# A change to a kernel

A Trainium2 kernel in raw Bass for eight cores. Each change is traced through the code before it is run; then its result is given, and at the end why.

## The inputs

From the reference program:

~~~python
D_MODEL = 1024
BATCH = 8
SEQ = 2048
DEPTH = 1
DEC_BATCH = 128
DEC_SEQ = 8
PAST_LEN = 16384
POOL_WINDOWS = (2, 4, 8, 16)
N_POOL_GROUPS = len(POOL_WINDOWS)
POOL_GROUP = D_MODEL // 8
D_POOL = N_POOL_GROUPS * POOL_GROUP
POOL_BUF = max(POOL_WINDOWS) - 1
HEAD_DIM = 128
D_HGRN = D_MODEL
N_HEADS = D_HGRN // HEAD_DIM
CHUNK = 64
D_FF = ((8 * D_MODEL // 3 + 255) // 256) * 256
D_IN = D_POOL + 4 * D_HGRN + 2 * D_MODEL
ALPHA = (2.0 * DEPTH) ** 0.25
BETA = (8.0 * DEPTH) ** -0.25
LN_EPS = 1e-5
RMS_EPS = 1e-6
def setup_inputs(seed: int = 0) -> dict:
    key = jax.random.key(seed)
    ks = jax.random.split(key, 24)
    nrm = lambda k, shape, s: jax.random.normal(k, shape, jnp.float32) * s
    Dl = DEPTH
    return {
        "x_prompt": nrm(ks[0], (BATCH, SEQ, D_MODEL), 1.0),
        "x_sample": nrm(ks[1], (DEC_BATCH, DEC_SEQ, D_MODEL), 1.0),
        "state_pool": nrm(ks[2], (Dl, DEC_BATCH, POOL_BUF, D_POOL), 1.0),
        "state_hgrn": nrm(ks[3], (Dl, DEC_BATCH, N_HEADS, HEAD_DIM, HEAD_DIM), 0.5),
        "c_prompt": nrm(ks[4], (BATCH, D_MODEL), 1.0),
        "c_sample": nrm(ks[5], (DEC_BATCH, D_MODEL), 1.0),
        "w_ada": nrm(ks[6], (Dl, D_MODEL, 6 * D_MODEL), 0.5 * D_MODEL ** -0.5),
        "b_ada": nrm(ks[7], (Dl, 6 * D_MODEL), 0.01),
        "w_in": nrm(ks[8], (Dl, D_MODEL, D_IN), D_MODEL ** -0.5),
        "w_pool_grp": nrm(ks[9], (Dl, N_POOL_GROUPS, POOL_GROUP, POOL_GROUP), POOL_GROUP ** -0.5),
        "pool_scale": 1.0 + nrm(ks[10], (Dl, D_POOL), 0.1),
        "lb_logits": nrm(ks[11], (Dl + 1, D_HGRN), 0.1),
        "hgrn_norm_w": 1.0 + nrm(ks[12], (Dl, D_HGRN), 0.1),
        "w_a": nrm(ks[13], (Dl, D_POOL, D_MODEL), BETA * D_POOL ** -0.5),
        "w_b": nrm(ks[14], (Dl, D_HGRN, D_MODEL), BETA * D_HGRN ** -0.5),
        "w_out": nrm(ks[15], (Dl, D_MODEL, D_MODEL), BETA * D_MODEL ** -0.5),
        "ln1_g": 1.0 + nrm(ks[16], (Dl, D_MODEL), 0.1),
        "ln1_b": nrm(ks[17], (Dl, D_MODEL), 0.01),
        "w_gate": nrm(ks[18], (Dl, D_MODEL, D_FF), D_MODEL ** -0.5),
        "w_up": nrm(ks[19], (Dl, D_MODEL, D_FF), D_MODEL ** -0.5),
        "w_down": nrm(ks[20], (Dl, D_FF, D_MODEL), BETA * D_FF ** -0.5),
        "ln2_g": 1.0 + nrm(ks[21], (Dl, D_MODEL), 0.1),
        "ln2_b": nrm(ks[22], (Dl, D_MODEL), 0.01),
    }
~~~

## The kernel

This version passes the check below. Parts that the changes do not touch are left out, as marked.

~~~python
import numpy as np
from contextlib import ExitStack
import concourse.bass as bass
import concourse.mybir as mybir
from concourse.bass_utils import run_bass_kernel_spmd
F32 = mybir.dt.float32
BF16 = mybir.dt.bfloat16
I32 = mybir.dt.int32
AF = mybir.ActivationFunctionType
ALU = mybir.AluOpType
ALPHA = 2.0 ** 0.25
LN_EPS = 1e-5
EPS2 = LN_EPS / (ALPHA * ALPHA)
RMS_EPS = 1e-6
NCORE = 8
NT = 2176
NWB = 6
# ... lines 18 to 23 stand in the diff
    dout = lambda n, s: nc.dram_tensor(n, list(s), F32, kind="ExternalOutput").ap()
    d_xT = din("xT", [128, 8, NT])
    d_cT = din("cT", [128, 8, 17])
    d_badaT = din("badaT", [128, 48])
    d_wada = din("wada", [24, 128, 2048])
    d_win = din("win", [18, 128, 2048])
    d_wpg = din("wpg", [128, 512])
    d_wma = din("wma", [8, 128, 1536])
    d_wmb = din("wmb", [8, 128, 2048])
    d_wo = din("wo", [4, 128, 2048])
    d_wgu = din("wgu", [22, 128, 2048])
    d_wd = din("wd", [16, 128, 1408])
    d_small = din("small", [128, 64])
    d_consts = din("consts", [128, NCONS])
    d_spT = din("spT", [128, 4, 16, 15])
    d_shg = din("shg", [16, 8, 128, 128])
    o_yT = dout("yT", [128, 8, NT])
    o_zpp = dout("zpp", [128, 4, 15])
    o_zps = dout("zps", [128, 4, 16, 15])
    o_nhp = dout("nhp", [8, 128, 128])
    o_nhs = dout("nhs", [16, 8, 128, 128])
    d_x1 = nc.dram_tensor("x1s", [128, 8, NT], F32, kind="Internal").ap()
    es = ExitStack()
    with es:
        ARENA_F = 53200
        arena = es.enter_context(nc.sbuf_tensor("arena", [128, ARENA_F], F32))
# ... lines 50 to 59 left out
        v3 = lambda a, n0: a.rearrange("p (a b) -> p a b", a=n0)
# ... lines 61 to 69 left out
        MODT = v3(carve(48 * 17, F32), 48)
# ... lines 71 to 73 left out
        LNC = carve(64, F32)
# ... lines 75 to 81 left out
        UT = v3(carve(8 * NT, BF16), 8)
        HT = UT
# ... lines 84 to 114 left out
        XIN = [v3(carve_at(yhg_off + i * 16384, 4096, F32), 8) for i in range(2)]
# ... lines 116 to 135 left out
        XR = [v3(carve_at(yhg_off, 4096, F32), 8), v3(carve_at(yhg_off + 16384, 4096, F32), 8), v3(carve_at(g_off, 4096, F32), 8)]
        RBQ = [carve_at(x2_off + 12288 + i * 1024, 512, BF16) for i in range(8)]
        TS1 = carve_at(x2_off + 12288 + 8192, 1024, F32)
        late_off = yhg_off + 64 * 1024
        AT, S_off = [], late_off + 12 * 1024
        for u in range(22):
            row = []
            for ti in range(4):
# ... lines 144 to 151 left out
                row.append(carve_at(off, 512, BF16))
            row.append(carve_at(S_off + u * 256, 128, BF16))
            AT.append(row)
# ... lines 155 to 161 left out
        XD = [carve_at(wbf_off, 4096, F32), carve_at(wbf_off + 16384, 4096, F32)]
        XD += [carve_at(yhg_off + i * 16384, 4096 if i < 2 else 1024, F32) for i in range(3)]
        XD = [v3(a, 8) for a in XD]
# ... lines 165 to 178 left out
        mrow8 = lambda pk: MODT[:, pk:pk + 8, 1:17].unsqueeze(3).to_broadcast([128, 8, 16, 8])
        x8 = lambda a: a.rearrange("p k (a b) -> p k a b", a=16)
        units, UI = [], {}
        def unit(kind, i, src, nel):
            UI[(kind, i)] = len(units)
            units.append((src, nel))
# ... lines 185 to 198 left out
        for u in range(22):
            unit("gu", u, d_wgu[u], 2048)
# ... lines 201 to 206 left out
        for w in range(NU):
            sl = w % NSTG if w < wd0 else w % 2
            cnt[sl] = cnt.get(sl, 0) + 1
            stg_slot.append(sl)
            stg_cnt.append(cnt[sl])
            last_in.append(prev.get(sl))
            prev[sl] = w
        wslot = lambda w: WBF[w % NWB] if w < wd0 else WD[w - wd0]
        HJ = [(h, t) for h in range(8) for t in range(5)]
# ... lines 216 to 218 left out
        for i in range(NJ):
            KV0.append(a)
            ST0.append(b)
            SB0.append(c)
            NP.append(d)
# ... lines 224 to 227 left out
        KV0.append(a)
        ST0.append(b)
        SB0.append(c)
        NP.append(d)
        prevP = lambda i: i - 1 if HJ[i][1] else None
        RO, RI, RC = [], {}, []
        def ring(kind, i, sem, v):
            RI[(kind, i)] = len(RO)
            RO.append((kind, i))
            RC.append((sem, v))
# ... lines 238 to 257 left out
        for i in range(24):
            freed[UI[("ada", i)]] = ("mod", i + 1)
        for h in range(8):
            freed[UI[("q", h)]] = ("pg", 5 * h + 5)
            freed[UI[("v", h)]] = ("pv", 5 * h + 5)
        for i in range(2):
            freed[UI[("pool", i)]] = ("z", 10 * (i + 1))
        HQ = [("b", j, ti) for j in range(2) for ti in range(5)] + [("a", j, ti) for j in range(2) for ti in range(5)]
        HQ += [(ab, j, ti) for j in range(2, 7) for ti in range(5) for ab in "ab"]
        HQ += [(ab, 7, ti) for ab in "ba" for ti in range(5)]
        HX = {key: x for x, key in enumerate(HQ)}
        HPAIR = [[(0, 1), (2, 7)][x % 2] for x in range(10)] + [[(0, 1), (2, 3), (4, 5), (6, 7)][x % 4] for x in range(10, 80)]
        for x, (ab, j, ti) in enumerate(HQ):
            freed[UI[("m" + ab, j)]] = ("mg", 2 * x + 2)
        zb = [("z", q) for q in range(8)] + [("h", 0), ("z", 8), ("z", 9), ("z", 10), ("h", 1), ("z", 11), ("z", 12), ("h", 2), ("z", 13)]
        zb += [("z", 14), ("z", 15), ("h", 3), ("z", 16), ("h", 4), ("z", 17), ("h", 5), ("z", 18), ("z", 19)] + [("h", x) for x in range(6, 10)]
        ZB, ypos = [], {zb.index(("z", min(19, y + 4 + y // 10))): y for y in range(13)}
        ypos.update({zb.index(("z", 19)): 13, zb.index(("h", 6)): 14, zb.index(("h", 7)): 16, zb.index(("h", 8)): 17, zb.index(("h", 9)): 19})
        yn = 0
        for k, st in enumerate(zb):
            ZB.append(st)
            while k in ypos and yn <= ypos[k]:
                ZB.append(("y", yn))
                yn += 1
        assert yn == 20
# ... lines 283 to 292 stand in the diff
        FO += [(u, ti) for u in range(4, 22) for ti in range(5)]
        FSET += [f % 4 for f in range(NEARLY, 110)]
        FPREV, before = [], {}
        for f in range(110):
            FPREV.append(before.get(FSET[f]))
            before[FSET[f]] = f
            freed[UI[("gu", FO[f][0])]] = ("ff", 2 * f + 2)
        names = ["cst", "sml", "ctl", "bad", "wpl", "setup", "sct", "wpgc", "co", "mod", "modt", "modx", "cast", "xi0", "xi1", "u", "us",
                 "pf", "pq", "pg", "pv", "ktt", "att", "kv", "po", "rs", "rb",
                 "th", "fa", "qs", "kc", "sg", "os", "vt", "sb", "s0b", "np",
                 "pp", "rr", "rp", "kt", "qd", "qx", "am", "st", "sa", "t1", "nv", "y", "rsc",
                 "q2", "vx", "s0p", "s0l", "s0s", "nps",
                 "z", "zc", "za", "mt", "yp", "ypa", "zs", "zsl0", "zsl1", "zsl2", "zsl3", "zpo", "zso", "dv",
                 "mg", "ta", "tm", "mrg", "out", "xo", "rbq", "lns", "lnv", "lnc", "lnb", "lnm", "lnx", "ht", "xa", "xsp",
                 "xr0", "xr1", "xr2", "ff", "fs", "at", "dn", "xd", "xl0", "xl1", "xl2", "xl3", "xl4", "yl", "yst"]
        names += ["stg%d" % i for i in range(NSTG)]
        s = {n: es.enter_context(nc.semaphore(n)) for n in names}
        LAGS = {0: (3, 6, 4, 7), 1: (1, 3, 2, 4)}
# ... lines 311 to 330 stand in the diff
        def _(e):
            def unit_ready(w):
                e.wait_ge(s["cast"], w + 1)
            def rbank(kind, i):
                idx = RI[(kind, i)]
                if idx >= NRING:
                    sem, v = RC[idx - NRING]
                    e.wait_ge(s[sem], v)
                return PS[idx % NRING]
            def mm8(out, wv, col, act, c0, n, sem, kc=8):
                for k in range(kc):
                    i = e.matmul(out, lhsT=wv[:, k, col:col + 128], rhs=act[:, k, c0:c0 + n], start=k == 0, stop=k == kc - 1)
                i.then_inc(sem, 1)
            def mods(i):
                w = UI[("ada", i)]
                unit_ready(w)
                wv = v3(wslot(w), 8)
                bk = rbank("mod", i)
                for jj in range(2):
                    for k in range(8):
                        m = e.matmul(bk[:, jj * 17:(jj + 1) * 17], lhsT=wv[:, k, jj * 128:(jj + 1) * 128], rhs=SCT[:, k, :], start=k == 0, stop=k == 7)
                m.then_inc(s["mod"], 1)
            def scores(i):
                h, t = HJ[i]
                nt = TILES[t][1] // 128
# ... lines 356 to 361 left out
                for ti in range(nt):
# ... lines 363 to 367 left out
                for ti in range(nt):
# ... lines 369 to 390 left out
            def outs(i):
                h, t = HJ[i]
                nt = TILES[t][1] // 128
# ... lines 394 to 397 left out
                if t < 4:
                    e.wait_ge(s["sb"], SB0[i] + 2)
                    for ti in range(nt):
# ... lines 401 to 414 left out
            def sums(i):
                nt = TILES[HJ[i][1]][1] // 128
# ... lines 417 to 419 left out
                for ti in range(nt):
                    m = e.matmul(PS[4][:, 256 + ti:257 + ti], lhsT=OSQ[:, ti * 128:(ti + 1) * 128], rhs=ONESB[:, 0:1], start=True, stop=True)
                m.then_inc(s["rs"], 1)
            def spread(i):
                h, t = HJ[i]
                nt = TILES[t][1] // 128
                bk = rbank("rb", i)
                e.wait_ge(s["nv"], 15 * (h + 1))
                for ti in range(nt):
# ... lines 429 to 495 left out
                    for ti in range(n // 128):
                        for k in range(8):
                            m = e.matmul(bk[:, ti * 128:(ti + 1) * 128], lhsT=UT[:, k, c0 + ti * 128:c0 + (ti + 1) * 128], rhs=vo[:, k, 0:128], start=k == 0, stop=k == 7)
                    m.then_inc(s["pv"], 1)
                if 0 <= it - 2 < NJ:
                    sums(it - 2)
                if 0 <= it - LAGY < NJ:
                    spread(it - LAGY)
                if i < NJ and t == 4:
                    mods(8 + 2 * h)
                    mods(9 + 2 * h)
                if NJ + 2 <= it < NJ + 2 + NZD:
                    pool_in(it - NJ - 2)
            e.wait_ge(s["modt"], 24)
            for kind, x in ZB:
                if kind == "z" and x >= NZD:
                    pool_in(x)
                elif kind == "y":
                    pool_out(x)
                elif kind == "h":
                    if x == 0:
                        e.wait_ge(s["y"], NJ)
                    half(x)
            e.wait_ge(s["za"], 20)
            e.wait_ge(s["ypa"], 20)
            for x in range(10, 80):
# ... lines 522 to 528 stand in the diff
                    if k == 0 and c:
                        e.wait_ge(s["lnv"], c)
                    for z_ in range(2):
                        e.wait_ge(s["rbq"], 2 * m + 1 + z_)
                        for tt in range(nt):
                            i = e.matmul(PS[4][:, 4 * z_ + tt:4 * z_ + tt + 1], lhsT=ring_[2 * (m % 4) + z_][:, tt * 128:(tt + 1) * 128], rhs=ONESB[:, 0:1], start=k == 0 and z_ == 0 and tt == 0, stop=k == 7 and z_ == 1 and tt == nt - 1)
                    i.then_inc(s["lns"], 1)
                else:
                    e.wait_ge(s["lnc"], c + 1)
                    if c:
                        e.wait_ge(s["lnx"], 4 * c)
                    for z_ in range(2):
                        for tt in range(nt):
                            for q in range(3):
                                i = e.matmul(PS[6 + z_][:, tt * 128:(tt + 1) * 128], lhsT=SPL[:, q, 4 * z_ + tt:4 * z_ + tt + 1].to_broadcast([128, 128]), rhs=IDB, start=q == 0, stop=q == 2)
                        i.then_inc(s["lnb"], 1)
            def gate_up(f):
                u, ti = FO[f]
                c0, n = TILES[ti]
                unit_ready(UI[("gu", u)])
# ... lines 549 to 555 stand in the diff
                mm8(PS[b0 + 1][:, :n], v3(wv[:, 1024:2048], 8), 0, HT, c0, n, s["ff"])
            e.wait_ge(s["mrg"], 40)
# ... lines 558 to 564 stand in the diff
                        e.wait_ge(s["xo"], o - 1)
                    mm8(PS[o % 2][:, :n], v3(wslot(UI[("wo", j // 2)]), 8), (j % 2) * 128, MRG, c0, n, s["out"])
                for part in steps.get(o, []):
                    ln_part(0, part)
                if o == 40:
                    e.wait_ge(s["xo"], 40)
                for f in FSTEP.get(o, []):
                    gate_up(f)
            e.wait_ge(s["lnx"], 20)
            for f in range(NEARLY, 110):
                gate_up(f)
            e.wait_ge(s["at"], 110)
            steps = ln_steps(1, "pair")
            for d in range(max(steps) + 1):
                if d < 40:
                    ti, j = d // 8, d % 8
                    c0, n = TILES[ti]
                    unit_ready(UI[("wd", 2 * j + 1)])
                    if d >= 4:
                        e.wait_ge(s["xd"], d - 3)
                    for kc in range(22):
                        wv = v3(WD[2 * j + kc // 11], 11)
                        i = e.matmul(PS[d % 4][:, :n], lhsT=wv[:, kc % 11, :], rhs=AT[kc][ti], start=kc == 0, stop=kc == 21)
                    i.then_inc(s["dn"], 1)
                for part in steps.get(d, []):
                    ln_part(1, part)
        @block.scalar
        def _(e):
# ... lines 593 to 605 left out
            def copy_kt(i):
                nt = TILES[HJ[i][1]][1] // 128
# ... lines 608 to 611 left out
                e.activation(out=KTT[:, :nt, :], in_=pkb[:, :nt, :], func=AF.Copy).then_inc(s["kc"], 1)
# ... lines 613 to 711 left out
                e.wait_ge(s["yp"], y + 1)
                e.activation(out=YPOOL[:, g, c0:c0 + n], in_=PS[3 + y % 2][:, :n], func=AF.Identity, scale=PSC[:, g:g + 1]).then_inc(s["ypa"], 1)
            def half(x):
                n = TILES[HQ[x][2]][1]
                e.wait_ge(s["mg"], 2 * x + 2)
                if x >= 4:
                    e.wait_ge(s["tm"], x - 3)
                e.activation(out=TA[x % 4][:, :n], in_=PS[HPAIR[x][1]][:, :n], func=AF.Tanh, scale=0.5).then_inc(s["ta"], 1)
            e.wait_ge(s["os"], NJ)
            for k, (kind, x) in enumerate(ZB):
                if kind == "z":
                    pool_evict(x)
                    if x in (2, 4, 6):
                        cast_to(UI[("mb", 0)] + x // 2 - 1)
                elif kind == "y":
                    pool_scale(x)
                else:
                    half(x)
            for x in range(10, 80):
                half(x)
                ab, j, ti = HQ[x]
                if x in (11, 13):
                    cast_to(UI[("ma", 2)] + (x == 13))
                if 2 <= j < 7 and ab == "a" and ti in (1, 3):
                    cast_to(UI[("ma" if ti == 1 else "mb", j + 1)])
                if j == 7 and (ab, ti) in (("b", 2), ("a", 0)):
# ... lines 738 to 749 stand in the diff
                    e.activation(out=ring_[2 * (m % 4) + 1][:, :n], in_=X[:, k, :n], func=AF.Square).then_inc(s["rbq"], 1)
                    return
                e.wait_ge(s["lnx"], 4 * c + k + 1)
                for kk in (2 * k, 2 * k + 1):
                    if which:
                        e.activation(out=X[:, kk, :n], in_=X[:, kk, :n], func=AF.Identity, scale=LG2[:, kk:kk + 1], bias=LB2[:, kk:kk + 1]).then_inc(s["yl"], 1)
                    elif ti < 4:
                        e.activation(out=HT[:, kk, TILES[ti][0]:TILES[ti][0] + n], in_=X[:, kk, :n], func=AF.Identity, scale=GS[:, kk:kk + 1], bias=BS[:, kk:kk + 1]).then_inc(s["ht"], 1)
            def gate(f):
                n = TILES[FO[f][1]][1]
                e.wait_ge(s["ff"], 2 * f + 1)
                if f >= 2:
                    e.wait_ge(s["at"], f - 1)
                e.activation(out=TF[f % 2][:, :n], in_=PS[2 * FSET[f]][:, :n], func=AF.Silu).then_inc(s["fs"], 1)
            e.wait_ge(s["mrg"], 40)
            e.wait_ge(s["modx"], 6)
            steps = ln_steps(0, "act")
            for o in range(51):
                for part in steps.get(o, []):
                    ln_part(0, part)
                if o in (2, 4):
                    cast_to(UI[("gu", o // 2 - 1)])
                if o == 39:
                    cast_to(UI[("gu", 3)])
                if o in (41, 43):
                    cast_to(UI[("gu", o // 2 - 16)])
                for f in FSTEP.get(o, []):
                    gate(f)
            for f in range(NEARLY, 110):
                gate(f)
                if FO[f][1] == 2:
                    u = FO[f][0]
                    cast_to(UI[("gu", u + 4)] if u < 18 else UI[("wd", u - 18)])
            e.wait_ge(s["at"], 110)
# ... lines 784 to 790 left out
        def _(e):
            TT = lambda out, in0, in1, op: e.tensor_tensor(out=out, in0=in0, in1=in1, op=op)
# ... lines 793 to 798 left out
            def seq(i):
                i.then_inc(s["dv"], 1)
                nseq[0] += 1
            def seq_wait():
                e.wait_ge(s["dv"], nseq[0])
            def mods(i):
                e.wait_ge(s["mod"], i + 1)
                TT(MODT[:, 2 * i:2 * i + 2, :], v3(PS[RI[("mod", i)] % NRING][:, 0:34], 2), BADAT[:, 2 * i:2 * i + 2].unsqueeze(2).to_broadcast([128, 2, 17]), ALU.add).then_inc(s["modt"], 1)
            def phase1(t):
                c0, n = TILES[t]
                X = XIN[t % 2]
                e.wait_ge(s["xi%d" % (t % 2)], 16 * (t // 2 + 1))
                if t < 4:
                    for k in range(8):
                        i = TS(UT[:, k, c0:c0 + n], X[:, k, :], mcol(8 + k), mcol(k), ALU.mult, ALU.add)
                    i.then_inc(s["u"], 1)
                else:
                    xs = X[:, :, 0:128]
                    seq(TT(x8(xs), x8(xs), mrow8(8), ALU.mult))
                    seq_wait()
                    TT(x8(UT[:, :, c0:c0 + n]), x8(xs), mrow8(0), ALU.add).then_inc(s["u"], 1)
            def mask(i):
                h, t = HJ[i]
                n = TILES[t][1]
                nt = n // 128
# ... lines 824 to 827 left out
                TT(AM[i % 2][:, :nt, :], v3(PS[3][:, :n], nt), MK.unsqueeze(1).to_broadcast([128, nt, 128]), ALU.mult).then_inc(s["am"], 1)
            def decay(i):
# ... lines 830 to 854 left out
                STT(KT[i % 2][:, :n], FA[i % 2][:, :n], -1.0, RR[:, :n], ALU.add, ALU.mult).then_inc(s["kt"], 1)
                if t == 4:
                    if h:
                        e.wait_ge(s["po"], i - 4)
                    TT(QX, QS[i % 2][:, :n], P[:, :n], ALU.mult).then_inc(s["qx"], 1)
            def states(i):
                h, t = HJ[i]
                if t < 4:
                    e.wait_ge(s["kv"], KV0[i] + 8)
                    for c in range(8):
# ... lines 865 to 871 left out
                        STT(SH[:, c, :], src, PP[i % 2][:, c * 64 + 63:c * 64 + 64], PS[5 + c % 2][:, (c // 2) * 128:(c // 2 + 1) * 128], ALU.mult, ALU.add).then_inc(s["st"], 1)
                        next(root[0], None)
                else:
                    for g in range(4):
                        e.wait_ge(s["kv"], KV0[i] + g + 1)
                        e.wait_ge(s["s0p"], h + 1)
                        STT(S0[:, g * 4:(g + 1) * 4, :], v3(PS[5 + g % 2][:, :], 4), C1[:, h:h + 1], S0[:, g * 4:(g + 1) * 4, :], ALU.mult, ALU.add).then_inc(s["sa"], 1)
# ... lines 879 to 884 left out
            def row_sums(i):
                h, t = HJ[i]
                nt = TILES[t][1] // 128
                e.wait_ge(s["rs"], i + 1)
                TS(RS[h % 2][:, 4 * t:4 * t + nt], PS[4][:, 256:256 + nt], 128.0 * RMS_EPS, None, ALU.add).then_inc(s["rsc"], 1)
            def rsqrt_head(h):
# ... lines 891 to 896 left out
                TS(RY.bitcast(I32), RY.bitcast(I32), -1, 0x5f3759df, ALU.mult, ALU.add).then_inc(nw, 1)
# ... lines 898 to 901 left out
                for _ in range(3):
                    e.wait_ge(nw, v)
                    TT(RT, RY, RY, ALU.mult).then_inc(nw, 1)
                    yield
                    e.wait_ge(nw, v + 1)
                    TT(RT, RT, RH, ALU.mult).then_inc(nw, 1)
                    yield
                    e.wait_ge(nw, v + 2)
                    STT(RY, RT, 1.5, RY, ALU.add, ALU.mult).then_inc(nw, 1)
# ... lines 911 to 918 left out
                TT(RT, RY, B[:, 0, 0:17], ALU.subtract).then_inc(nw, 1)
# ... lines 920 to 923 left out
            def normed(i):
# ... lines 925 to 928 left out
                TT(YHG[:, h, c0:c0 + n], T1[h % 2][:, c0:c0 + n], PS[RI[("rb", i)] % NRING][:, :n], ALU.mult).then_inc(s["y"], 1)
# ... lines 930 to 939 left out
            TT(TMP8, SMALL[:, 4:12], SMALL[:, 12:20], ALU.subtract).then_inc(s["co"], 1)
            e.wait_ge(s["sct"], 2)
            TS(C0, TMP8, 0.25, 0.75, ALU.mult, ALU.add).then_inc(s["co"], 1)
            TS(C1, TMP8, -0.25, 0.25, ALU.mult, ALU.add).then_inc(s["co"], 1)
# ... lines 944 to 948 left out
            TS(MODT[:, 8:16, :], MODT[:, 8:16, :], 1.0, None, ALU.add).then_inc(s["modx"], 1)
# ... lines 950 to 977 left out
            TS(MODT[:, 32:40, :], MODT[:, 32:40, :], 1.0, None, ALU.add).then_inc(s["modx"], 1)
# ... lines 979 to 982 left out
            TT(gcol(GS), gcol(LG1), MODT[:, 32:40, 0:1], ALU.mult).then_inc(s["modx"], 1)
            seq(TT(gcol(BS), gcol(LB1), MODT[:, 32:40, 0:1], ALU.mult))
            seq_wait()
            TT(gcol(BS), gcol(BS), MODT[:, 24:32, 0:1], ALU.add).then_inc(s["modx"], 1)
# ... lines 987 to 993 left out
            def pool_windows(y):
# ... lines 995 to 1001 left out
                for j in range(g + 1):
                    sh = 1 << j
                    if ti == 4:
                        nx = PAS if j % 2 == 0 else PBS
                        seq_wait()
                        if j == 0:
                            e.wait_ge(s["mt"], y)
                        seq(TT(nx[:, :, 2 * sh - 1:24], cur[:, :, 2 * sh - 1:24], cur[:, :, sh - 1:24 - sh], ALU.add))
                    else:
                        nx = PA if j % 2 == 0 else PB
                        seq_wait()
                        if j == 0 and y:
                            e.wait_ge(s["mt"], y)
                        seq(TT(nx[:, 2 * sh - 1:528], cur[:, 2 * sh - 1:528], cur[:, sh - 1:528 - sh], ALU.add))
                    cur = nx
                seq_wait()
# ... lines 1018 to 1023 left out
                if ti == 0:
                    seq(i)
                    seq(TT(T16, cur[:, 16:32], INVC[:, g, :], ALU.mult))
                    seq_wait()
                    i = TT(M[:, 0:16], T16, Z[:, 16:32], ALU.subtract)
                i.then_inc(s["mt"], 1)
            def half(x):
                ab, j, ti = HQ[x]
                c0, n = TILES[ti]
                e.wait_ge(s["ta"], x + 1)
                e.wait_ge(s["mg"], 2 * x + 2)
                out = TB[j][:, c0:c0 + n] if x < 10 else (TC[:, c0:c0 + n] if 70 <= x < 75 else TM[x % 4][:, :n])
                if 10 <= x < 20:
                    if x >= 14:
                        e.wait_ge(s["mrg"], x - 13)
                elif x == 70:
                    e.wait_ge(s["zso"], 64)
                elif x >= 75:
                    e.wait_ge(s["mrg"], 36 if x == 79 else 35)
                elif 20 <= x < 70:
                    e.wait_ge(s["mrg"], 8 + x - 20 if x < 24 else 10 + (x - 24) // 2 + 1)
                STT(out, TA[x % 4][:, :n], 1.0, PS[HPAIR[x][0]][:, :n], ALU.add, ALU.mult).then_inc(s["tm"], 1)
            for kind, x in ZB:
                if kind == "y":
                    continue
                if kind == "z":
                    pool_windows(x)
                else:
                    half(x)
            e.wait_ge(s["mt"], 20)
            for x in range(10, 80):
# ... lines 1055 to 1063 stand in the diff
                    e.wait_ge(s["lns"], 8 * c + 8)
                    seq(TS(mean, PS[4][:, 0:nt], 1.0 / 1024, None, ALU.mult))
                    seq_wait()
                    seq(TT(msq, mean, mean, ALU.mult))
                    seq_wait()
                    STT(var, PS[4][:, 4:4 + nt], 1.0 / 1024, msq, ALU.mult, ALU.subtract).then_inc(s["lnv"], 1)
                    e.wait_ge(s["lnv"], c + 1)
                    seq(TS(var, var, EPS2, None, ALU.add))
                    seq_wait()
                    seq(TS(rstd.bitcast(I32), var.bitcast(I32), 1, None, ALU.arith_shift_right))
                    seq_wait()
                    seq(TS(rstd.bitcast(I32), rstd.bitcast(I32), -1, 0x5f3759df, ALU.mult, ALU.add))
                    seq(TS(hx, var, -0.5, None, ALU.mult))
                    for _ in range(3):
                        seq_wait()
                        seq(TT(msq, rstd, rstd, ALU.mult))
                        seq_wait()
                        seq(TT(msq, msq, hx, ALU.mult))
                        seq_wait()
                        seq(STT(rstd, msq, 1.5, rstd, ALU.add, ALU.mult))
                    seq_wait()
                    V, L = LNC[:, 0:8], LNC[:, 32:40]
                    if c:
                        e.wait_ge(s["lnb"], 2 * c)
                    seq(e.tensor_copy(out=SPL[:, 0, :], in_=V))
                    seq_wait()
                    seq(TT(L, V, SPL[:, 0, :], ALU.subtract))
                    seq_wait()
                    seq(e.tensor_copy(out=SPL[:, 1, :], in_=L))
                    seq_wait()
                    seq(TT(L, L, SPL[:, 1, :], ALU.subtract))
# ... lines 1095 to 1124 stand in the diff
                    t_ = TS1[:, 128 * j:128 * j + 128] if which == 0 else LNTS[:, 0:128]
                    if which and j:
                        e.wait_ge(sem, o)
                    seq(TT(s3(t_), s3(PS[o % (4 if which else 2)][:, 0:128]), mrow(pk + j), ALU.mult))
# ... lines 1129 to 1134 stand in the diff
                u, ti = FO[f]
                n = TILES[ti][1]
                e.wait_ge(s["fs"], f + 1)
                e.wait_ge(s["ff"], 2 * f + 2)
                TT(AT[u][ti], TF[f % 2][:, :n], PS[2 * FSET[f] + 1][:, :n], ALU.mult).then_inc(s["at"], 1)
            steps = ln_steps(0, "dve")
            for o in range(51):
                if o < 40:
                    evict(0, o)
                for part in steps.get(o, []):
                    ln_part(0, part)
                for f in FSTEP.get(o, []):
                    gate_mul(f)
            for f in range(NEARLY, 110):
                if FO[f] == (6, 0):
                    e.wait_ge(s["xsp"], 16 * 5)
                gate_mul(f)
            steps = ln_steps(1, "dve")
            for d in range(max(steps) + 1):
                if d < 40:
                    evict(1, d)
                for part in steps.get(d, []):
                    ln_part(1, part)
        @block.gpsimd
        def _(e):
            for i in range(NJ):
# ... lines 1161 to 1173 left out
                    if h:
                        e.wait_ge(s["kv"], KV0[i - 4])
                    e.tensor_tensor(out=VX, in0=VT[i % 3][:, 0, :].unsqueeze(1).to_broadcast([128, 4, 128]), in1=SM4B.unsqueeze(2).to_broadcast([128, 4, 128]), op=ALU.mult).then_inc(s["vx"], 1)
                    e.wait_ge(s["s0b"], h + 1)
                    e.tensor_tensor(out=S0, in0=S0, in1=P3[:, :, 7:8].to_broadcast([128, 16, 128]), op=ALU.mult).then_inc(s["s0p"], 1)
                else:
                    if t < 2:
                        w = UI[("ada", 8 + 2 * h + t)]
                    else:
                        w = UI[("qv"[t - 2], h + 1)] if h < 7 else UI[("pool", t - 2)]
                    sem, v = freed[w - NWB]
                    e.wait_ge(s["stg%d" % stg_slot[w]], 16 * stg_cnt[w])
                    e.wait_ge(s["cast"], w)
                    e.wait_ge(s[sem], v)
                    e.tensor_copy(out=wslot(w), in_=STG[stg_slot[w]]).then_inc(s["cast"], 1)
            e.wait_ge(s["s0s"], 16 * 8)
            for x in range(10, 80):
                ab, j, ti = HQ[x]
                c0, n = TILES[ti]
                if j < 2:
                    e.wait_ge(s["tm"], x + 1)
                    e.tensor_tensor(out=MRG[:, j, c0:c0 + n], in0=TM[x % 4][:, :n], in1=TB[j][:, c0:c0 + n], op=ALU.add).then_inc(s["mrg"], 1)
                elif j == 7:
                    if ab == "a":
                        e.wait_ge(s["tm"], x + 1)
                        e.tensor_tensor(out=MRG[:, j, c0:c0 + n], in0=TM[x % 4][:, :n], in1=TC[:, c0:c0 + n], op=ALU.add).then_inc(s["mrg"], 1)
# ... lines 1200 to 1212 stand in the diff
            issued = [0]
            def load_to(w1):
                while issued[0] <= min(w1, NU - 1):
                    w = issued[0]
                    issued[0] += 1
                    src, nel = units[w]
                    if last_in[w] is not None:
                        e.wait_ge(s["cast"], last_in[w] + 1)
                    e.dma_start(out=STG[stg_slot[w]][:, :nel], in_=src).then_inc(s["stg%d" % stg_slot[w]], 16)
            def load_xin(t):
                c0, n = TILES[t]
                if t >= 2:
                    e.wait_ge(s["u"], t - 1)
                e.dma_start(out=XIN[t % 2][:, :, 0:n], in_=d_xT[:, :, c0:c0 + n]).then_inc(s["xi%d" % (t % 2)], 16)
            def head_out(h):
                e.wait_ge(s["np"], h + 1)
                e.dma_start(out=o_nhp[h], in_=NHP[h % 2]).then_inc(s["nps"], 16)
                e.wait_ge(s["sa"], 4 * h + 4)
                e.dma_start(out=o_nhs[:, h].rearrange("n k v -> k n v"), in_=S0).then_inc(s["s0s"], 16)
            e.dma_start(out=CONS, in_=d_consts).then_inc(s["cst"], 16)
            e.dma_start(out=SMALL, in_=d_small).then_inc(s["sml"], 16)
            e.dma_start(out=CTF, in_=d_cT).then_inc(s["ctl"], 16)
            e.dma_start(out=BADAT, in_=d_badaT).then_inc(s["bad"], 16)
            e.dma_start(out=WPGS, in_=d_wpg).then_inc(s["wpl"], 16)
            load_to(7)
            e.wait_ge(s["wpgc"], 1)
            load_xin(0)
            load_to(UI[("v", 0)])
            load_xin(1)
            load_to(UI[("ada", 9)])
            load_xin(2)
            load_xin(3)
            for h in range(8):
                if h:
                    head_out(h - 1)
                    e.wait_ge(s["s0s"], 16 * h)
                else:
                    load_xin(4)
                e.dma_start(out=S0, in_=d_shg[:, h].rearrange("n k v -> k n v")).then_inc(s["s0l"], 16)
                load_to(UI[("q", h + 2)] if h < 6 else (UI[("pool", 0)] if h == 6 else UI[("ma", 0)]))
            head_out(7)
            load_to(UI[("mb", 1)])
            e.wait_ge(s["s0s"], 16 * 8)
            e.wait_ge(s["zs"], 4)
            for g in range(4):
                e.dma_start(out=ZPS[g][:, :, 1:16], in_=d_spT[:, g]).then_inc(s["zsl%d" % g], 16)
            for g in range(4):
                e.wait_ge(s["za"], 5 * g + 4)
                e.dma_start(out=o_zpp[:, g, :], in_=ZPT[g][:, 0:15]).then_inc(s["zpo"], 16)
                e.wait_ge(s["za"], 5 * g + 5)
                e.dma_start(out=o_zps[:, g], in_=ZPS[g][:, :, 9:24]).then_inc(s["zso"], 16)
# ... lines 1264 to 1291 stand in the diff
                c0, n = TILES[ti]
                e.dma_start(out=XD[ti][:, :, 0:n], in_=d_x1[:, :, c0:c0 + n]).then_inc(s["xl%d" % ti], 16)
            e.wait_ge(s["ff"], 200)
            load_xd(0)
            load_to(UI[("wd", 5)])
            e.wait_ge(s["ff"], 220)
            load_to(UI[("wd", 15)])
            load_xd(1)
            for ti in range(5):
                c0, n = TILES[ti]
                if ti < 3:
                    e.wait_ge(s["dn"], 8 * ti + 8)
                    load_xd(ti + 2)
                e.wait_ge(s["yl"], 8 * ti + 8)
                e.dma_start(out=o_yT[:, :, c0:c0 + n], in_=XD[ti][:, :, 0:n]).then_inc(s["yst"], 16)
            e.wait_ge(s["yst"], 16 * 5)
            e.wait_ge(s["nps"], 16 * 8)
            e.wait_ge(s["s0s"], 16 * 8)
            e.wait_ge(s["zpo"], 64)
            e.wait_ge(s["zso"], 64)
    return nc
def _units(w, kc, ncol):
    Kd, N = w.shape
    assert Kd == kc * 128
    nu = N // ncol
    return np.ascontiguousarray(w.reshape(kc, 128, nu, ncol).transpose(2, 1, 0, 3).reshape(nu, 128, kc * ncol))
_NC_CACHE = {}
def prep_inputs(x_prompt, x_sample, state_pool, state_hgrn, c_prompt, c_sample,
# ... lines 1320 to 1344 left out
    small = np.zeros((128, 64), np.float32)
    small[:, 0:4] = colT(pool_scale, 4)
    small[:, 4:12] = colT(lb_logits[0], 8)
    small[:, 12:20] = colT(lb_logits[1], 8)
    small[:, 20:28] = colT(hgrn_norm_w, 8)
    small[:, 28:36] = colT(ln1_g, 8)
    small[:, 36:44] = colT(ln1_b, 8)
    small[:, 44:52] = colT(ln2_g, 8)
    small[:, 52:60] = colT(ln2_b, 8)
# ... lines 1354 to 1367 left out
    for c in (range(NCORE) if cores is None else cores):
# ... lines 1369 to 1376 left out
        in_maps.append({"xT": xT, "cT": cT, "badaT": badaT, "wada": wada_u, "win": win_u, "wpg": wpg, "wma": wma_u, "wmb": wmb_u,
                        "wo": wo_u, "wgu": wgu_u, "wd": wd_u, "small": small, "consts": consts, "spT": spT, "shg": shg})
# ... lines 1379 to 1408 left out
~~~

## The check

Each version is built for the chip and then run in the instruction-level simulator with its race detector on. The run must end, and the outputs must be finite and agree with the reference within bounds. A version can fail by a data race, a semaphore race, a deadlock, NaN or inf, wrong values, a read of memory that it has not written, or a refusal by the build. The simulator fills memory that was never written with NaN and refuses most reads of bytes that still belong to an earlier tile.

## Change 1, to the kernel above

~~~diff
--- before.py
+++ after.py
@@ -18,6 +18,7 @@
 NSTG = 3
 NCONS = 1104
 TILES = [(0, 512), (512, 512), (1024, 512), (1536, 512), (2048, 128)]
+OT = [[4, 0, 1, 2, 3], [0, 1, 2, 3, 4]]
 def build_nc():
     nc = bass.Bass("TRN2", target_bir_lowering=False)
     din = lambda n, s: nc.dram_tensor(n, list(s), F32, kind="ExternalInput").ap()
@@ -283,10 +284,10 @@
         NZD = 4
         for u in range(4):
             freed[UI[("wo", u)]] = ("out", 40)
-        FO = [(u, ti) for ti in range(2) for u in range(2)] + [(0, 2), (1, 2)]
-        FO += [(u, ti) for u in (2, 3) for ti in range(3)] + [(u, 3) for u in range(4)] + [(u, 4) for u in range(4)]
+        FO = [(u, ti) for ti in range(2) for u in range(2)] + [(0, 4), (1, 4)] + [(u, ti) for ti in range(2) for u in (2, 3)]
+        FO += [(u, 2) for u in range(4)] + [(2, 4), (3, 4)] + [(u, 3) for u in range(4)]
         FSTEP = {}
-        for f, o in enumerate((19, 22, 27, 30, 40, 40, 41, 42, 43, 44, 45, 46, 47, 48, 49, 50)):
+        for f, o in enumerate((27, 30, 35, 38, 40, 40, 40, 41, 42, 43, 44, 45, 46, 47, 48, 48)):
             FSTEP.setdefault(o, []).append(f)
         NEARLY = 16
         FSET = [1] * 4 + [f % 2 for f in range(4, NEARLY)]
@@ -311,20 +312,22 @@
         def ln_steps(which, kind):
             lp, lb, ls, lq = LAGS[which]
             at = {}
-            for ti in range(5):
+            for p, ti in enumerate(OT[which]):
                 if kind == "pair":
                     for k in range(8):
-                        at.setdefault(8 * ti + k + lp, []).append(("pair", ti, k))
-                    at.setdefault(8 * ti + 7 + lb, []).append(("bcast", ti, 0))
+                        at.setdefault(8 * p + k + lp, []).append(("pair", ti, k))
+                    at.setdefault(8 * p + 7 + lb, []).append(("bcast", ti, 0))
                 if kind == "dve":
-                    at.setdefault(8 * ti + 7 + ls, []).append(("small", ti, 0))
+                    at.setdefault(8 * p + 7 + ls, []).append(("small", ti, 0))
                     for q in range(4):
-                        at.setdefault(8 * ti + 7 + lq + q, []).append(("piece", ti, q))
+                        at.setdefault(8 * p + 7 + lq + q, []).append(("piece", ti, q))
+                    if which == 0 and ti == 4:
+                        at.setdefault(8 * p + 14 + lq, []).append(("rows", ti, 0))
                 if kind == "act":
                     for k in range(8):
-                        at.setdefault(8 * ti + k, []).append(("pair", ti, k))
+                        at.setdefault(8 * p + k, []).append(("pair", ti, k))
                     for q in range(4):
-                        at.setdefault(8 * ti + 8 + lq + q, []).append(("piece", ti, q))
+                        at.setdefault(8 * p + 8 + lq + q, []).append(("piece", ti, q))
             return at
         block = es.enter_context(nc.Block())
         @block.tensor
@@ -522,7 +525,7 @@
                 half(x)
             def ln_part(which, part):
                 kind, ti, k = part
-                c, nt = 5 * which + ti, TILES[ti][1] // 128
+                c, nt = 5 * which + OT[which].index(ti), TILES[ti][1] // 128
                 if kind == "pair":
                     m = 8 * c + k
                     ring_ = RBD if which else RBQ
@@ -549,7 +552,7 @@
                 if FPREV[f] is not None:
                     e.wait_ge(s["at"], FPREV[f] + 1)
                 if u < 4:
-                    e.wait_ge(s["ht"], 8 * ti + 8)
+                    e.wait_ge(s["ht"], 8 * OT[0].index(ti) + 8)
                 wv = wslot(UI[("gu", u)])
                 b0 = 2 * FSET[f]
                 mm8(PS[b0][:, :n], v3(wv[:, 0:1024], 8), 0, HT, c0, n, s["ff"])
@@ -558,7 +561,7 @@
             steps = ln_steps(0, "pair")
             for o in range(51):
                 if o < 40:
-                    ti, j = o // 8, o % 8
+                    ti, j = OT[0][o // 8], o % 8
                     c0, n = TILES[ti]
                     unit_ready(UI[("wo", 3)])
                     if o >= 2:
@@ -738,12 +741,13 @@
                     cast_to(UI[("wo", 1 + 2 * (ab == "a"))])
             def ln_part(which, part):
                 kind, ti, k = part
-                c, n = 5 * which + ti, TILES[ti][1]
-                X = XD[ti] if which else XR[ti % 3]
+                p = OT[which].index(ti)
+                c, n = 5 * which + p, TILES[ti][1]
+                X = XD[ti] if which else XR[p % 3]
                 if kind == "pair":
                     m = 8 * c + k
                     ring_ = RBD if which else RBQ
-                    e.wait_ge(s["xd" if which else "xo"], 8 * ti + k + 1)
+                    e.wait_ge(s["xd" if which else "xo"], 8 * p + k + 1)
                     if m >= 4:
                         e.wait_ge(s["lns"], m - 3)
                     e.activation(out=ring_[2 * (m % 4)][:, :n], in_=X[:, k, :n], func=AF.Copy).then_inc(s["rbq"], 1)
@@ -1055,9 +1059,10 @@
                 half(x)
             def ln_part(which, part):
                 kind, ti, q = part
-                c, n = 5 * which + ti, TILES[ti][1]
+                p = OT[which].index(ti)
+                c, n = 5 * which + p, TILES[ti][1]
                 nt = n // 128
-                X = XD[ti] if which else XR[ti % 3]
+                X = XD[ti] if which else XR[p % 3]
                 mean, rstd = LNC[:, 0:nt], LNC[:, 4:4 + nt]
                 msq, var, hx, lo = [LNC[:, 8 + 8 * a_:8 + 8 * a_ + nt] for a_ in range(4)]
                 if kind == "small":
@@ -1095,30 +1100,32 @@
                     seq_wait()
                     e.tensor_copy(out=SPL[:, 2, :], in_=L).then_inc(s["lnc"], 1)
                     return
+                if kind == "rows":
+                    X = X[:, :, 0:128]
+                    T8 = v3(TS1, 8)
+                    e.wait_ge(s["xa"], 8 * p + 8)
+                    seq(TT(x8(T8), x8(X), mrow8(32), ALU.mult))
+                    seq_wait()
+                    TT(x8(HT[:, :, 2048:2176]), x8(T8), mrow8(24), ALU.add).then_inc(s["ht"], 8)
+                    return
                 xs = X[:, 2 * q:2 * q + 2, :n]
                 e.wait_ge(s["lnb"], 2 * c + 2)
                 e.wait_ge(s["rbq"], 16 * c + 16)
                 TT(xs, xs, PS[6][:, :n].unsqueeze(1).to_broadcast([128, 2, n]), ALU.subtract).then_inc(s["lnm"], 1)
                 e.wait_ge(s["lnm"], 4 * c + q + 1)
                 TT(xs, xs, PS[7][:, :n].unsqueeze(1).to_broadcast([128, 2, n]), ALU.mult).then_inc(s["lnx"], 1)
-                if which == 0 and ti == 4 and q == 3:
-                    X = XR[ti % 3][:, :, 0:128]
-                    T8 = v3(TS1, 8)
-                    e.wait_ge(s["xa"], 8 * 5)
-                    seq(TT(x8(T8), x8(X), mrow8(32), ALU.mult))
-                    seq_wait()
-                    TT(x8(HT[:, :, 2048:2176]), x8(T8), mrow8(24), ALU.add).then_inc(s["ht"], 8)
             def evict(which, o):
-                ti, j = o // 8, o % 8
+                p, j = o // 8, o % 8
+                ti = OT[which][p]
                 n = TILES[ti][1]
                 sem, psem, pk = (s["xd"], s["dn"], 40) if which else (s["xo"], s["out"], 16)
-                X = XD[ti] if which else XR[ti % 3]
+                X = XD[ti] if which else XR[p % 3]
                 e.wait_ge(psem, o + 1)
                 if j == 0:
                     if which:
                         e.wait_ge(s["xl%d" % ti], 16)
                     else:
-                        e.wait_ge(s["xr%d" % (ti % 3)], 16 * (ti // 3 + 1))
+                        e.wait_ge(s["xr%d" % (p % 3)], 16 * (p // 3 + 1))
                 if ti < 4:
                     STT(X[:, j, :n], PS[o % (4 if which else 2)][:, :n], mcol(pk + j), X[:, j, :n], ALU.mult, ALU.add).then_inc(sem, 1)
                 else:
@@ -1129,6 +1136,8 @@
                     seq_wait()
                     TT(X[:, j, :n], t_, X[:, j, :n], ALU.add).then_inc(sem, 1)
             LNTS = Z32
+            seq(e.memset(LNC, 0.0))
+            seq_wait()
             e.wait_ge(s["modx"], 6)
             e.wait_ge(s["mrg"], 40)
             def gate_mul(f):
@@ -1200,13 +1209,13 @@
                 elif ab == "b":
                     e.wait_ge(s["tm"], x + 1)
                     e.tensor_tensor(out=MRG[:, j, c0:c0 + n], in0=TM[(x - 1) % 4][:, :n], in1=TM[x % 4][:, :n], op=ALU.add).then_inc(s["mrg"], 1)
-            for ti in range(5):
+            for p, ti in enumerate(OT[0]):
                 n = TILES[ti][1]
-                X = XR[ti % 3]
+                X = XR[p % 3]
                 for k in range(8):
-                    e.wait_ge(s["lnx"], 4 * ti + k // 2 + 1)
+                    e.wait_ge(s["lnx"], 4 * p + k // 2 + 1)
                     if ti < 4:
-                        e.wait_ge(s["ht"], 8 * ti + k + 1)
+                        e.wait_ge(s["ht"], 8 * p + k + 1)
                     e.tensor_scalar(out=X[:, k, :n], in0=X[:, k, :n], scalar1=LG1[:, k:k + 1], scalar2=LB1[:, k:k + 1], op0=ALU.mult, op1=ALU.add).then_inc(s["xa"], 1)
         @block.sync
         def _(e):
@@ -1264,28 +1273,28 @@
                 if g < 2:
                     load_to(UI[("mb", 1)] + g)
             load_to(UI[("gu", 1)])
-            def load_xr(ti):
-                c0, n = TILES[ti]
-                e.dma_start(out=XR[ti % 3][:, :, 0:n], in_=d_xT[:, :, c0:c0 + n]).then_inc(s["xr%d" % (ti % 3)], 16)
-            def spill(ti):
-                c0, n = TILES[ti]
-                e.wait_ge(s["xa"], 8 * ti + 8)
-                if ti == 4:
-                    e.wait_ge(s["ht"], 40)
-                e.dma_start(out=d_x1[:, :, c0:c0 + n], in_=XR[ti % 3][:, :, 0:n]).then_inc(s["xsp"], 16)
+            def load_xr(p):
+                c0, n = TILES[OT[0][p]]
+                e.dma_start(out=XR[p % 3][:, :, 0:n], in_=d_xT[:, :, c0:c0 + n]).then_inc(s["xr%d" % (p % 3)], 16)
+            def spill(p):
+                c0, n = TILES[OT[0][p]]
+                e.wait_ge(s["xa"], 8 * p + 8)
+                if OT[0][p] == 4:
+                    e.wait_ge(s["ht"], 8 * p + 8)
+                e.dma_start(out=d_x1[:, :, c0:c0 + n], in_=XR[p % 3][:, :, 0:n]).then_inc(s["xsp"], 16)
             e.wait_ge(s["mg"], 150)
             load_xr(0)
             load_xr(1)
             e.wait_ge(s["mg"], 160)
             load_xr(2)
             load_to(UI[("gu", 4)])
-            for ti in range(5):
-                if ti >= 3:
-                    load_to(UI[("gu", ti + 2)])
-                spill(ti)
-                if ti < 2:
-                    e.wait_ge(s["xsp"], 16 * (ti + 1))
-                    load_xr(ti + 3)
+            for p in range(5):
+                if p >= 3:
+                    load_to(UI[("gu", p + 2)])
+                spill(p)
+                if p < 2:
+                    e.wait_ge(s["xsp"], 16 * (p + 1))
+                    load_xr(p + 3)
             load_to(UI[("wd", 3)])
             e.wait_ge(s["xsp"], 16 * 5)
             def load_xd(ti):
~~~

### Trace

1. Hunks in order.
   - `OT`: position-to-tile table; LN1 runs 4,0,1,2,3 and LN2 is unchanged.
   - `FO`, `FSTEP`: order and steps of the sixteen early gate/up items; touches AT, PS[0..3], `ff`, `fs`, `at`.
   - `ln_steps`: keyed by position p; adds a DVE part `rows` at step 8p+14+7 = 21.
   - PE `ln_part`, `gate_up`, out loop: c, the `ht` threshold and ti go by position.
   - ACT and DVE `ln_part`, `evict`: `XR[p % 3]`, `xo`, `xr*` by position; the tile-4 HT write becomes `rows`.
   - DVE: `memset(LNC, 0.0)`.
   - Pool affine and sync `load_xr`/`spill`: by position.

2. `FO` coverage. Items 0-3: (0,0),(1,0),(0,1),(1,1); 4-5: (0,4),(1,4); 6-9: (2,0),(3,0),(2,1),(3,1); 10-13: (0..3,2); 14-15: (2,4),(3,4); 16-19: (0..3,3). That is 20 distinct pairs, so 110 in all. `FSTEP` has 16 entries, matching NEARLY. The last item of u=0..3 is still f=16..19, so `freed` for those units is numerically unchanged. ACT's later cast test `FO[f][1] == 2` fires for none of 16-19, and the old (u,4) items did not fire it either.

3. LN1 schedule, LAGS (3,6,4,7). Position 0: PE pairs at 3..10, DVE small at 11, PE bcast at 13, DVE pieces at 14..17, rows at 21. Position 1: DVE pieces 22..25, ACT pieces 23..26. Position 4: pairs to 42, small 43, bcast 45, DVE pieces 46..49, ACT pieces 47..50. All lie inside `range(51)`.

4. Does a 128-column first tile leave unwritten statistics? With nt=1, `mean` is LNC column 0 and `rstd` column 4, yet `V = LNC[:, 0:8]` is copied whole. Previously the first tile had nt=4 and filled all eight. The new `seq(e.memset(LNC, 0.0))` followed by `seq_wait()` fills them on the same engine first. SPL is therefore written in full. PE reads only SPL columns 0 and 4 for this tile.

5. PS[4] with nt=1: the start flag is on k=0, z_=0, tt=0, so the bank's bits clear and column 4's first matmul overwrites. The Trainium skill's PSUM page gives exactly this: clear per bank × quadrants, then overwrite where the bit is clear. DVE reads `PS[4][:, 0:1]` and `PS[4][:, 4:5]`, both written. At c=1 the new start waits `lnv` >= 1, which comes after both reads. PS[6] and PS[7] have columns 0..127 written and only those are read.

6. Can `ht` be met by the wrong increments? It now has DVE's +8 first and ACT's 32 afterwards. ACT's first increment (position 1) follows `e.wait_ge(s["lnx"], 4 * c + k + 1)` = 5. DVE raises `lnx` to 5 at step 22, after `rows` at step 21 in its strict FIFO, and through a wait on its own `lnm`. The kernel relies on in-order DVE completion elsewhere: `phase1` puts one `u` increment on the last of eight writes. Hence `ht` is 8 after rows, 16 after tile 0, and 40 after tile 3. `gate_up` waits 8 for tile 4, 16 for tile 0, 24 for tile 1, 32 for tile 2, 40 for tile 3. They agree.

7. Does `rows` deadlock? It waits `xa` >= 8. Pool at p=0 waits only `lnx` 1..4, given at DVE steps 14..17, and skips `ht` because ti=4. Pool at p=1 waits `ht` >= 9, which needs rows and then ACT. No cycle.

8. XR reuse. Position 0 uses XR[0]; `spill(0)` waits `xa` 8 and `ht` 8, so the read of X by `rows` is over. `load_xr(3)` waits `xsp` 16. `evict` at o=24 waits `xr0` >= 32. Position 1: `spill(1)` waits `xa` 16, pool having waited for ACT's HT reads; then `xsp` 32 and `load_xr(4)` into XR[1], awaited as `xr1` >= 32. The final `xsp` 80 counts all five.

9. TS1. Tile-4 evictions now write it at o=0..7, each j in its own 128 columns, and `rows` rewrites it at 21 behind those reads on the same engine. The start moves from o=32 to o=0. DVE has already waited `mrg` 40, which ends the halves; the adjoining RBQ bytes were already used from o=0 after the same wait. The carving of earlier occupants is left out, so nothing stronger can be said.

10. HT columns 2048:2176 alias UT. Their write at step 21 comes after `mrg` 40, as do the earliest HT writes of the old order; the merge depends on all `tm` and thus all `mg` matmuls. Closed.

11. Early gates by step. f=0 at 27 needs `ht` 16 (ACT 23..26). f=2 at 35 needs 24 (ACT 31..34), and f=3 at 38 the same. f=4, 5 at 40 need 8. f=6 at 40 needs unit gu2. `cast_to(UI[("gu", 3)])` stands at ACT step 39, and gu2 must be cast by then since `cast` counts units in order. Such casts into wo slots wait `out` 40, which PE gives at step 39, needing only `xo` 38. f=10 at 44 needs `ht` 32 (ACT 39..42). No engine waits on a later step of another.

12. Banks. f=0..3 use PS[2], PS[3]. f=4 is set 0, PS[0] and PS[1]; PE waits `xo` 40 at o=40 before its gates, so the evictions are done. f=6 waits `at` >= 5: gate 4 on ACT and DVE precede in their loops. f=16, 17 wait for f=14, 15; sets 2 and 3 come after `lnx` 20, which frees PS[4], PS[6] and PS[7].

13. Loads by sync. gu4 precedes the spill loop and depends on casts at ACT steps up to 4. gu5 precedes `spill(3)` and depends on the cast of gu2 at step 39; sync reaches it after `xa` 24. ACT step 43 needs gu5's DMA, which does not depend on ACT beyond 39. gu6 precedes `spill(4)` similarly. Closed.

14. AT[u][4] at `S_off + u * 256` is now written at f=4, 5, 14, 15 instead of after `lnx` 20. Does it hit live bytes? MRG is dead, since PE's f=4 follows the last out matmul. XR is not hit on the old evidence: old f=16..19 wrote these without an `xsp` wait. RBQ is the remaining candidate, and the relation of `x2_off` to `late_off` is left out. If they were equal, AT[0..3][4] would cover exactly RBQ[0], whose last LN1 use is m=36, read by PE at step 39; gate 4's `ff` follows it on PE. That layout is safe; others cannot be checked.

15. LN2: `OT[1]` is the identity, so p = ti throughout, and `rows` is guarded by `which == 0`. Operands of `rows` are SBUF fp32 with a bf16 output, the same as in the removed block.

16. Weighing: the uninitialised LNC columns are closed by the memset, the mixed `ht` increments by the `lnx` 5 wait, and XR reuse by the `ht`/`xsp` waits. The riskiest new access is the early AT[u][4] write, whose layout is partly unseen. The nearest ordering that closes it is PE's program order before `ff` of f=4. The forecast is a pass.

Verdict before the run: it passes the check (chance of passing: 82 in 100).

### Result

The version passed the check. It also gave the right result on a Trainium2 chip.

## Why change 1 passed

A near version read memory that it had not written, or went out of bounds:

~~~text
RuntimeError: Attempt to read data for sbuf tensor arena (id: 6) accessed memory that's partially uninitialized
~~~

From that version to this one:

~~~diff
--- before.py
+++ after.py
@@ -1137,4 +1137,6 @@
                     TT(X[:, j, :n], t_, X[:, j, :n], ALU.add).then_inc(sem, 1)
             LNTS = Z32
+            seq(e.memset(LNC, 0.0))
+            seq_wait()
             e.wait_ge(s["modx"], 6)
             e.wait_ge(s["mrg"], 40)
~~~

The place most likely to break is the first LN1 tile. `OT` now starts with tile 4, 128 columns wide, so `nt` is 1. The small part then writes only LNC column 0 (`mean`) and column 4 (`rstd`) of the first eight. Yet `V, L = LNC[:, 0:8], LNC[:, 32:40]` is copied whole by `seq(e.tensor_copy(out=SPL[:, 0, :], in_=V))`. In the kernel before the change, tile 0 came first with `nt` 4, and columns 0 to 7 were all written before that copy.

`seq(e.memset(LNC, 0.0))` followed by `seq_wait()` now writes all of LNC on the same engine before any LN part. The near version lacks just those two lines and stops with "accessed memory that's partially uninitialized" in the tensor `arena`. The message names no instruction. As the two added lines write only LNC and end the fault, the unwritten bytes are in LNC, and the copy of `V` is the first printed read that takes columns 1 to 3 and 5 to 7.

The deciding rule is the check's: most reads of memory never written are refused, and a copy like this one is among them. PE would use only SPL columns 0 and 4 for that tile, so the missing values would likely not have reached an output; the near version on a chip is not run.

The reordered `ht` counts also hold: ACT's first increment waits `lnx` 5, which DVE raises after `rows` has added 8.

The trace in hindsight. The forecast was right. Step 4 decided it: it found the whole-width copy of `V` and the memset that fills it, which is what the near run confirms. 

Step 9 rested on left-out carving for the earlier occupants of TS1. Step 11 rested on the left-out body of `cast_to` and part of the unit list. Step 14 assumed, openly, that `x2_off` equals `late_off`. The pass settles that the simulator found no fault at these places in the tested program; it does not show the left-out addresses.

To carry over. When a reorder puts a narrower tile first, check each fixed-width read of shared scratch against what that first tile writes; a wider tile may have been filling the remaining columns until then.
